# A change to a kernel

A Trainium2 kernel in Tile. Each change is traced through the code before it is run; then its result is given, and at the end why.

## The inputs

From the reference program:

~~~python
D_MODEL = 1024
BATCH = 1
SEQ = 1024
DEPTH = 1
GRID_W = 64
HEAD_DIM = 64
NA_HEADS = 8
NA_KH_MAX = 8
NA_KW = 16
NA_WIDTH = NA_HEADS * HEAD_DIM
SWA_Q_HEADS = 8
SWA_KV_HEADS = 2
SWA_WINDOW = 128
SWA_BLOCK = 128
SWA_Q_WIDTH = SWA_Q_HEADS * HEAD_DIM
SWA_KV_WIDTH = SWA_KV_HEADS * HEAD_DIM
ROPE_THETA = 500000.0
ROPE_DIM = HEAD_DIM // 4
D_FF = 4 * D_MODEL
IN_WIDTH = 3 * NA_WIDTH + SWA_Q_WIDTH + 2 * SWA_KV_WIDTH + 2 * D_MODEL
IN_SPLITS = [
    NA_WIDTH,
    2 * NA_WIDTH,
    3 * NA_WIDTH,
    3 * NA_WIDTH + SWA_Q_WIDTH,
    3 * NA_WIDTH + SWA_Q_WIDTH + SWA_KV_WIDTH,
    3 * NA_WIDTH + SWA_Q_WIDTH + 2 * SWA_KV_WIDTH,
    3 * NA_WIDTH + SWA_Q_WIDTH + 2 * SWA_KV_WIDTH + D_MODEL,
]
DEEPNORM_ALPHA = (2.0 * DEPTH) ** 0.25
DEEPNORM_BETA = (8.0 * DEPTH) ** -0.25
LN_EPS = 1e-5
MASK_VALUE = -1e30
kernel_name = "hybrid_natten_swa_gated_deepnorm_encoder"
_drawn_inputs = setup_inputs
def setup_inputs(seed: int = 0) -> dict:
    key = jax.random.key(seed)
    ks = jax.random.split(key, 24)
    f32 = jnp.float32
    beta = DEEPNORM_BETA
    def nrm(k, shape, scale):
        return jax.random.normal(k, shape, f32) * scale
    col_scale = jnp.concatenate([
        jnp.ones((2 * NA_WIDTH,), f32), jnp.full((NA_WIDTH,), beta, f32),
        jnp.ones((SWA_Q_WIDTH + SWA_KV_WIDTH,), f32), jnp.full((SWA_KV_WIDTH,), beta, f32),
        jnp.ones((2 * D_MODEL,), f32)])
    w_in = nrm(ks[1], (DEPTH, D_MODEL, IN_WIDTH), D_MODEL ** -0.5) * col_scale
    return {
        "x": jax.random.normal(ks[0], (BATCH, SEQ, D_MODEL), f32),
        "ln0_g": 1.0 + nrm(ks[2], (D_MODEL,), 0.05),
        "ln0_b": nrm(ks[3], (D_MODEL,), 0.02),
        "w_in": w_in,
        "b_in": nrm(ks[4], (DEPTH, IN_WIDTH), 0.02),
        "na_rpb": nrm(ks[5], (DEPTH, NA_HEADS, 2 * NA_KH_MAX - 1, 2 * NA_KW - 1), 0.1),
        "swa_sink": nrm(ks[6], (DEPTH, SWA_Q_HEADS), 0.5),
        "w_branch_na": nrm(ks[7], (DEPTH, NA_WIDTH, D_MODEL), NA_WIDTH ** -0.5 * beta),
        "w_branch_swa": nrm(ks[8], (DEPTH, SWA_Q_WIDTH, D_MODEL), SWA_Q_WIDTH ** -0.5 * beta),
        "w_out": nrm(ks[9], (DEPTH, D_MODEL, D_MODEL), D_MODEL ** -0.5 * beta),
        "b_out": nrm(ks[10], (DEPTH, D_MODEL), 0.02),
        "ln1_g": 1.0 + nrm(ks[11], (DEPTH, D_MODEL), 0.05),
        "ln1_b": nrm(ks[12], (DEPTH, D_MODEL), 0.02),
        "w_ff1": nrm(ks[13], (DEPTH, D_MODEL, D_FF), D_MODEL ** -0.5 * beta),
        "b_ff1": nrm(ks[14], (DEPTH, D_FF), 0.02),
        "w_ff2": nrm(ks[15], (DEPTH, D_FF, D_MODEL), D_FF ** -0.5 * beta),
        "b_ff2": nrm(ks[16], (DEPTH, D_MODEL), 0.02),
        "ln2_g": 1.0 + nrm(ks[17], (DEPTH, D_MODEL), 0.05),
        "ln2_b": nrm(ks[18], (DEPTH, D_MODEL), 0.02),
    }
def setup_inputs(seed=0):
    import zlib
    import numpy as np
    out = dict(_drawn_inputs(seed))
    spreads = {}
    factors = {'ln0_b': 2.981,
     'b_in': 8.0,
     'na_rpb': 8.0,
     'swa_sink': 8.0,
     'w_branch_na': 3.9,
     'w_branch_swa': 5.052,
     'w_out': 3.07,
     'b_out': 3.455,
     'ln1_b': 2.88,
     'b_ff1': 6.77,
     'b_ff2': 3.496,
     'ln2_b': 2.908}
    for name, (base, spread) in spreads.items():
        noise = np.random.default_rng([zlib.crc32(name.encode()), seed]).standard_normal(out[name].shape)
        drawn = base * np.exp(spread * noise) if base else spread * noise
        out[name] = __import__('jax').numpy.asarray(drawn.astype(out[name].dtype))
    for name, factor in factors.items():
        out[name] = (out[name] * factor).astype(out[name].dtype)
    return out
~~~

## The kernel

This version passes the check below.

~~~python
import math
from contextlib import ExitStack
import numpy as np
import concourse.bass as bass
import concourse.tile as tile
from concourse import mybir
from concourse._compat import with_exitstack
F32 = mybir.dt.float32
F32R = mybir.dt.float32r
AF = mybir.ActivationFunctionType
ALU = mybir.AluOpType
P = 128
D = 1024
S = 1024
NK = D // P
GW = 64
ROWS = S // GW
NCG = 8
DFF = 4096
ALPHA = 2.0 ** 0.25
EPS = 1e-5
NEG = -1e30
C_QK = 0
C_V = 8
C_QB = 12
C_KB = 16
C_VB = 17
C_G = 18
C_F1 = 34
C_G1 = 66
C_B1 = 74
C_G0 = 82
C_B0 = 90
N_PAR = 98
N_AHEAD = 4
D_W = 8, 12
D_NA = 4
D_ROPE = 4, 20, 8
LAG = 3
LAG2 = 2
LO_ON = (3, 5, 7), (1, 3, 5, 7)
W_LO=1,
W_HI=0,
ST0=2
NO_DVE = ()
NO0=4
N_GATES = (2,), (3,), (4,), (), (5, 6, 7)
SPLIT = .25, .45
W_ON = 'v'
CNT = 48, 72
N_PRE = 188
TAIL = 16
TC = {}
MANUAL = {mybir.EngineType.PE, mybir.EngineType.Activation, mybir.EngineType.DVE, mybir.EngineType.Pool,
          mybir.EngineType.SP}
PSB = dict(mm=2, s=2, t=2, o=2)
SWAP = [(i + 8) % 16 if i < 16 else i for i in range(32)]
@with_exitstack
def encoder_block(ctx, tc, x, w_in, w_na, w_swa, w_out, w_ff1, w_ff2, par, rows, rpbp, sink,
                  ident_d, masks_d, rope_d, out):
    nc = tc.nc
    PE, ACT, DVE, POOL = nc.tensor, nc.scalar, nc.vector, nc.gpsimd
    def b32(ap):
        return ap.bitcast(F32)
    cp = ctx.enter_context(tc.tile_pool(name="const", bufs=1))
    r3p = ctx.enter_context(tc.tile_pool(name="r3p", bufs=1))
    r1p = ctx.enter_context(tc.tile_pool(name="r1p", bufs=1))
    wp = ctx.enter_context(tc.tile_pool(name="wp", bufs=3))
    pp = ctx.enter_context(tc.tile_pool(name="pp", bufs=2, space=bass.MemoryType.PSUM))
    dp = ctx.enter_context(tc.tile_pool(name="dp", bufs=1, space=bass.MemoryType.DRAM))
    pstags = ("mm", "s", "t", "o")
    def psum(tag):
        return pp.tile([P, 512], F32, tag=tag, name=f"ps_{tag}", bufs=PSB[tag])
    ident = cp.tile([P, P], F32, name="ident")
    nc.sync.dma_start(ident, ident_d)
    prm = cp.tile([P, N_PAR], F32, name="prm")
    nc.scalar.dma_start(prm, par)
    snk = cp.tile([P, 2, 8], F32, name="snk")
    nc.scalar.dma_start(snk[:, 0, :], sink.partition_broadcast(P))
    mhalf = cp.tile([P, 1], F32, name="mhalf")
    POOL.memset(mhalf, -0.5)
    def row_bc(i):
        return rows[i].partition_broadcast(P)
    xn0_d = dp.tile([NCG, P, D], F32, name="xn0_d")
    xn1_d = dp.tile([NCG, P, D], F32, name="xn1_d")
    sg_d = dp.tile([N_AHEAD, 2, 2, P, 512], F32, name="sg_d")
    e_d = dp.tile([8, 8, 31, 24], F32, name="e_d")
    xv = x.rearrange("(g t) d -> g t d", g=NCG)
    ov = out.rearrange("(g t) d -> g t d", g=NCG)
    def ln_stats(z, pool, tag):
        st = pool.tile([P, 2, 6], F32, tag=tag + "st", name="st", bufs=2)
        mv = pool.tile([P, 4], F32, tag=tag + "mv", name="mv", bufs=3)
        for i in range(2):
            DVE.bn_stats(out=st[:, i, :], in_=z[:, i * 512:(i + 1) * 512])
        DVE.bn_aggr(out=mv[:, 0:2], in_=st)
        DVE.tensor_scalar(out=mv[:, 2:3], in0=mv[:, 1:2], scalar1=EPS, scalar2=None, op0=ALU.add)
        POOL.tensor_tensor(out=mv[:, 3:4], in0=mv[:, 2:3], in1=mhalf, op=ALU.pow)
        return mv
    n_w = [0, 2]
    def w_pair(shape=(P, 8, P)):
        i = n_w[0] % n_w[1]
        n_w[0] += 1
        return [wp.tile(list(shape), F32R, tag=f"{t}{i}", name=t, bufs=1) for t in ("whi", "wlo")]
    W_ENG = dict(v=DVE, p=POOL)[W_ON]
    def dma_w(srcs):
        raw = wp.tile([P, 8, P], F32, tag="raw", name="raw", bufs=2)
        for k0, nk, c0, ncol, src in srcs:
            nc.sync.dma_start(raw[:, k0:k0 + nk, c0:c0 + ncol], src.rearrange("(k p) c -> p k c", p=P))
        return raw
    def load_w(srcs):
        return split_w(dma_w(srcs))
    def split_w(raw):
        hi, lo = w_pair()
        ACT.copy(hi, raw)
        DVE.tensor_tensor(out=lo, in0=raw, in1=b32(hi), op=ALU.subtract)
        return hi, lo
    hT = r1p.tile([P, 2, NK, S], F32R, tag="r1", name="hT")
    ln = r3p.tile([P, 8, D], F32, tag="r3", name="ln")
    actx = ExitStack()
    ap = actx.enter_context(tc.tile_pool(name="ap", bufs=2, reuse_waits="tile"))
    def normalise(z, mv):
        POOL.tensor_scalar(out=mv[:, 2:3], in0=mv[:, 0:1], scalar1=mv[:, 3:4], scalar2=-1.0,
                           op0=ALU.mult, op1=ALU.mult)
        ACT.activation(z, z, AF.Identity, bias=mv[:, 2:3], scale=mv[:, 3:4])
    def ln0_load(half):
        for g in range(half * 4, half * 4 + 4):
            nc.sync.dma_start(ln[:, g, :], xv[g])
    ln_mv = {}
    def ln0_stats(g):
        mv = ln_mv[g] = ln_stats(ln[:, g, :], cp, "l0")
        POOL.tensor_scalar(out=mv[:, 2:3], in0=mv[:, 0:1], scalar1=mv[:, 3:4], scalar2=-1.0,
                           op0=ALU.mult, op1=ALU.mult)
    def ln0_norm(g, on_dve=False):
        z, mv = ln[:, g, :], ln_mv[g]
        if on_dve:
            DVE.tensor_scalar(out=z, in0=z, scalar1=mv[:, 0:1], scalar2=mv[:, 3:4], op0=ALU.subtract, op1=ALU.mult)
        else:
            ACT.activation(z, z, AF.Identity, bias=mv[:, 2:3], scale=mv[:, 3:4])
    ln_ps = {}
    def ln0_bank(half, k):
        ln_ps[half, k] = psum(("t", "s", "o")[(half * NK + k) % 3])
    def ln0_t(half, k, g):
        PE.transpose(ln_ps[half, k][:, g * P:(g + 1) * P], ln[:, half * 4 + g, k * P:(k + 1) * P], ident)
    def ln0_turn(half, k):
        cs = slice(half * 512, (half + 1) * 512)
        ps = ln_ps[half, k]
        tag = ("vt", "pth", "x2", "ptl")[k % 4]
        t = ap.tile([P, 512], F32, tag=tag, name="t", bufs=2 if tag[0] == "p" else 1)
        ACT.activation(t, ps, AF.Identity, bias=prm[:, C_B0 + k:C_B0 + k + 1], scale=prm[:, C_G0 + k:C_G0 + k + 1])
        DVE.tensor_copy(hT[:, 0, k, cs], t)
        (POOL if k in LO_ON[half] else DVE).tensor_tensor(out=hT[:, 1, k, cs], in0=t, in1=b32(hT[:, 0, k, cs]),
                                               op=ALU.subtract)
    def h_perm(part, k, half):
        return hT[:, part, k, half * 512:(half + 1) * 512]
    def h_nat(part, k, half):
        return hT[:, part, k, :].rearrange("p (g r c) -> p r g c", g=NCG, c=8)[:, half * 8:(half + 1) * 8]
    def gemm3(ps, w, act, nk=NK, k0=0, first=True, last=True):
        hi, lo = w
        for k in range(nk):
            f, l = first and k == 0, last and k == nk - 1
            PE.matmul(ps, hi[:, k0 + k, :], act(0, k), start=f, stop=False)
            PE.matmul(ps, hi[:, k0 + k, :], act(1, k), start=False, stop=False)
            PE.matmul(ps, lo[:, k0 + k, :], act(0, k), start=False, stop=l)
    def gemm3_steps(ps, w, act):
        hi, lo = w[:2]
        for k in range(NK):
            for i, (a, b) in enumerate(((hi, 0), (hi, 1), (lo, 0))):
                yield
                PE.matmul(ps, a[:, k, :], act(b, k), start=(k == 0 and i == 0), stop=(k == NK - 1 and i == 2))
    later = []
    def defer(*fns, pe=False):
        later.append([fns[0], fns[1:], pe])
    def flush(pe=True):
        for e in list(later):
            if e[0] <= 0 and (pe or not e[2]):
                later.remove(e)
                e[1][0]()
                if e[1][1:]:
                    defer(*e[1][1:])
    def proj_v(w, bias, hsel, store):
        vv = ap.tile([P, 8, 2, 2, 64], F32R, tag="vv", name="vv")
        store.append(vv)
        for half in range(2):
            ps = psum("mm")
            yield from gemm3_steps(ps, w, lambda part, k: hsel(part, k, half))
            vt = ap.tile([P, 512], F32, tag="vt", name="vt", bufs=1)
            ACT.activation(vt, ps, AF.Identity, bias=bias, scale=1.0)
            def turn(vt=vt, half=half):
                pt = psum("t")
                for i in range(4):
                    PE.transpose(pt[:, i * P:(i + 1) * P], vt[:, i * P:(i + 1) * P], ident)
                pv = pt.rearrange("p (g h f) -> p g h f", g=4, h=2)
                hh = vv[:, half * 4:half * 4 + 4, :, 0, :]
                ACT.copy(hh, pv)
                DVE.tensor_tensor(out=vv[:, half * 4:half * 4 + 4, :, 1, :], in0=pv, in1=b32(hh), op=ALU.subtract)
            defer(8, turn, pe=True)
    def cols(c0):
        return [(0, 8, 0, P, w_in[:, c0:c0 + P])]
    def cols_na(h):
        return [(0, 8, 0, 64, w_in[:, h * 64:(h + 1) * 64]),
                (0, 8, 64, 64, w_in[:, 512 + h * 64:512 + (h + 1) * 64])]
    def proj_na_qk(h, w, store):
        q = ap.tile([P, S], F32R, tag="q", name="q", bufs=3)
        kh = ap.tile([P, S], F32R, tag="kh", name="kh")
        kl = ap.tile([P, S], F32R, tag="kl", name="kl")
        store.append((q, kh, kl))
        bq, bk = prm[0:64, C_QK + h:C_QK + h + 1], prm[64:P, C_QK + h:C_QK + h + 1]
        for half in range(2):
            cs = slice(half * 512, (half + 1) * 512)
            ps = psum("mm")
            yield from gemm3_steps(ps, w, lambda part, k: h_perm(part, k, half))
            def evac(cs=cs, ps=ps):
                ACT.activation(q[0:64, cs], ps[0:64, :], AF.Identity, bias=bq, scale=1.0)
                ACT.activation(kh[64:P, cs], ps[64:P, :], AF.Identity, bias=bk, scale=1.0)
                ACT.activation(kh[0:64, cs], ps[64:P, :], AF.Identity, bias=bk, scale=1.0)
            def evac2(cs=cs, ps=ps):
                DVE.scalar_tensor_tensor(out=q[64:P, cs], in0=ps[0:64, :], scalar=bq, in1=b32(q[0:64, cs]),
                                         op0=ALU.add, op1=ALU.subtract)
                DVE.scalar_tensor_tensor(out=kl[64:P, cs], in0=ps[64:P, :], scalar=bk, in1=b32(kh[64:P, cs]),
                                         op0=ALU.add, op1=ALU.subtract)
                DVE.tensor_copy(kl[0:64, cs], b32(kl[64:P, cs]))
            defer(0, evac, D_NA, evac2)
    mk = ap.tile([P, 640], F32, tag="mk", name="mk", bufs=1)
    bd = ap.tile([P, 384], F32, tag="x1", name="bd")
    rt = ap.tile([P, 2, S], F32, tag="vv", name="rt")
    def na_bias(h):
        tb = ap.tile([P, 16, 3, 8], F32, tag="x2", name="tb", bufs=1)
        for r in range(16):
            nc.sync.dma_start(tb[r * 8:(r + 1) * 8].rearrange("p a g c -> p a (g c)"),
                              e_d[h, :, 15 - r:31 - r, :])
        POOL.tensor_scalar(out=tb, in0=tb, scalar1=8.0, scalar2=None, op0=ALU.mult)
        bm = ap.tile([P, 896], F32, tag="x1", name="bm")
        for o, g0, n, m in ((0, 0, 3, mk[:, 0:384]), (384, 1, 2, mk[:, 384:640]), (640, 0, 2, mk[:, 384:640])):
            for g in range(n):
                POOL.tensor_tensor(
                    out=bm[:, o + g * P:o + (g + 1) * P].rearrange("p (a c) -> p a c", c=8),
                    in0=tb[:, :, g0 + g, :],
                    in1=m[:, g * P:(g + 1) * P].rearrange("p (a c) -> p a c", c=8), op=ALU.add)
        def bias_of(j):
            return bm[:, 384:640] if j == 0 else bm[:, 640:896] if j == 7 else bm[:, 0:384]
        return bias_of
    n_rope = [0]
    def rope(ps, bias, half, then):
        cs = slice(half * 512, (half + 1) * 512)
        b = []
        def evac():
            tag = ("x2", "wlo2")[n_rope[0] % 2]
            n_rope[0] += 1
            b.append((ap if tag == "x2" else wp).tile([P, 512], F32, tag=tag, name="qf", bufs=1))
            ACT.activation(b[0], ps, AF.Identity, bias=bias, scale=1.0)
        def turn():
            qf = b[0]
            qs = ap.tile([P, 512], F32, tag="vt", name="qs", bufs=1)
            DVE.stream_shuffle(qs, qf, SWAP)
            POOL.tensor_tensor(out=qf, in0=qf, in1=rt[:, 0, cs], op=ALU.mult)
            POOL.tensor_tensor(out=qs, in0=qs, in1=rt[:, 1, cs], op=ALU.mult)
            POOL.tensor_tensor(out=qf, in0=qf, in1=qs, op=ALU.add)
        hi, lo = then
        defer(0, evac, D_ROPE[0], turn, D_ROPE[1], lambda: hi(b[0]), D_ROPE[2], lambda: lo(b[0]))
    def proj_swa_k(w, store):
        khs = [ap.tile([P, S], F32R, tag="kh", name="kh") for _ in range(2)]
        kls = [ap.tile([P, S], F32R, tag="kl", name="kl") for _ in range(2)]
        store.append((khs, kls))
        for half in range(2):
            cs = slice(half * 512, (half + 1) * 512)
            ps = psum("mm")
            yield from gemm3_steps(ps, w, lambda part, k: h_nat(part, k, half))
            def hi(kf, cs=cs):
                for i in range(2):
                    a, b = slice(i * 64, i * 64 + 64), slice(64 - i * 64, 128 - i * 64)
                    ACT.copy(khs[i][a, cs], kf[a])
                    ACT.copy(khs[i][b, cs], kf[a])
            def lo(kf, cs=cs):
                for i in range(2):
                    a, b = slice(i * 64, i * 64 + 64), slice(64 - i * 64, 128 - i * 64)
                    DVE.tensor_tensor(out=kls[i][a, cs], in0=kf[a], in1=b32(khs[i][a, cs]), op=ALU.subtract)
                    DVE.tensor_copy(kls[i][b, cs], b32(kls[i][a, cs]))
            rope(ps, prm[:, C_KB:C_KB + 1], half, (hi, lo))
    def proj_swa_q(hp, w, store):
        qs = [ap.tile([P, S], F32R, tag="q", name="q", bufs=3) for _ in range(2)]
        store.extend(qs)
        for half in range(2):
            cs = slice(half * 512, (half + 1) * 512)
            ps = psum("mm")
            yield from gemm3_steps(ps, w, lambda part, k: h_nat(part, k, half))
            def hi(qf, cs=cs):
                for i in range(2):
                    a = slice(i * 64, i * 64 + 64)
                    ACT.copy(qs[i][a, cs], qf[a])
            def lo(qf, cs=cs):
                for i in range(2):
                    a, b = slice(i * 64, i * 64 + 64), slice(64 - i * 64, 128 - i * 64)
                    DVE.tensor_tensor(out=qs[i][b, cs], in0=qf[a], in1=b32(qs[i][a, cs]), op=ALU.subtract)
            rope(ps, prm[:, C_QB + hp:C_QB + hp + 1], half, (hi, lo))
    def band(j):
        return bd[:, 128:384] if j == 0 else bd[:, 0:256] if j == 7 else bd
    def gate_w(gi, f):
        return cols(2304 + gi * D + f * P)
    def gate_half(i, w, half):
        f, gi = 8 - N_AHEAD + i // 2, i % 2
        ps = psum("mm")
        yield from gemm3_steps(ps, w, lambda part, k: h_perm(part, k, half))
        def evac():
            s_ = wp.tile([P, 512], F32, tag="wlo2" if i == 1 else "whi2", name="sa", bufs=1)
            ACT.activation(s_, ps, AF.Identity, bias=prm[:, C_G + gi * 8 + f:C_G + gi * 8 + f + 1], scale=1.0)
            nc.sync.dma_start(sg_d[i // 2, gi, half], s_)
        defer(0, evac)
    def gate_ahead(i):
        def both(w):
            yield from gate_half(i, w, 0)
            yield from gate_half(i, w, 1)
        return gate_w(i % 2, 8 - N_AHEAD + i // 2), both
    def blocks(todo):
        todo = list(todo)
        got = {}
        def fetch(j):
            raw = dma_w(todo[j][0])
            def split_hi():
                if j not in got:
                    got[j] = w_pair()
                    ACT.copy(got[j][0], raw)
            def split_lo():
                if len(got[j]) == 2:
                    got[j].append(0)
                    W_ENG.tensor_tensor(out=got[j][1], in0=raw, in1=b32(got[j][0]), op=ALU.subtract)
            def both():
                split_hi()
                split_lo()
            defer(D_W[0], split_hi, D_W[1], split_lo)
            return both
        force = {0: fetch(0)}
        yield
        for j, (_, run) in enumerate(todo):
            force[j]()
            if j + 1 < len(todo):
                force[j + 1] = fetch(j + 1)
            yield from run(got[j])
    swa_kv, swa_v, swa_q, na_qk, na_v = [], [], [], [], []
    class Head:
        def __init__(self, n):
            self.n = n
            self.pairs = {}
        def get(self):
            n = self.n
            if n < 8:
                khs, kls = swa_kv[0]
                return (swa_q[n], khs[n // 4], kls[n // 4]), swa_v[0], n // 4, band, n, 4 + n // 2, (n % 2) * 64
            h = n - 8
            return na_qk[h], na_v[h // 2], h % 2, na_bias_of[h], None, h // 2, (h % 2) * 64
    na_bias_of = {}
    heads = [Head(n) for n in range(16)]
    def part_a(s):
        hd, t = heads[s // 4], s % 4
        (q, kh, kl), _, _, bias_of, sink_h, _, _ = hd.get()
        st = ap.tile([P, 8], F32, tag="st", name="st", bufs=4)
        pns = []
        for i in range(2):
            j = 2 * t + i
            c0, c1 = max(j - 1, 0), min(j + 2, 8)
            n = (c1 - c0) * P
            ps = psum("s")
            PE.matmul(ps[:, :n], q[:, j * P:(j + 1) * P], kh[:, c0 * P:c1 * P], start=True, stop=False)
            PE.matmul(ps[:, :n], q[:, j * P:(j + 1) * P], kl[:, c0 * P:c1 * P], start=False, stop=True)
            p = ap.tile([P, 384], F32, tag="ss", name="ss", bufs=6)
            DVE.tensor_tensor_reduce(out=p[:, :n], in0=ps[:, :n], in1=bias_of(j), scale=1.0, scalar=NEG,
                                     op0=ALU.add, op1=ALU.max, accum_out=st[:, i:i + 1])
            pns.append((p, n, c0))
        if sink_h is None:
            DVE.tensor_scalar(out=st[:, 2:4], in0=st[:, 0:2], scalar1=-0.125, scalar2=None, op0=ALU.mult)
        else:
            DVE.tensor_scalar(out=st[:, 2:4], in0=st[:, 0:2], scalar1=snk[:, 1, sink_h:sink_h + 1],
                              scalar2=-0.125, op0=ALU.max, op1=ALU.mult)
        hd.pairs[t] = pns, st
    def part_e(s):
        if s >= 64:
            return
        hd, t = heads[s // 4], s % 4
        pns, st = hd.pairs[t]
        sink_h = hd.get()[4]
        for i in range(2):
            p, n, c0 = pns[i]
            ACT.activation(p[:, :n], p[:, :n], AF.Exp, bias=st[:, 2 + i:3 + i], scale=0.125,
                           accum_out=st[:, 4 + i:5 + i])
        if sink_h is not None:
            ACT.activation(st[:, 6:8], st[:, 2:4], AF.Exp, bias=snk[:, 0, sink_h:sink_h + 1], scale=1.0)
    def part_a2(s):
        if s >= 64:
            return
        hd, t = heads[s // 4], s % 4
        pns, st = hd.pairs[t]
        sink_h = hd.get()[4]
        if sink_h is not None:
            DVE.tensor_tensor(out=st[:, 4:6], in0=st[:, 4:6], in1=st[:, 6:8], op=ALU.add)
        DVE.reciprocal(out=st[:, 6:8], in_=st[:, 4:6])
        for i in range(2):
            p, n, c0 = pns[i]
            DVE.tensor_scalar(out=p[:, :n], in0=p[:, :n], scalar1=st[:, 6 + i:7 + i], scalar2=None, op0=ALU.mult)
    def part_b(s, between):
        hd, t = heads[s // 4], s % 4
        pns = hd.pairs[t][0]
        order = []
        for c in range(max(2 * t - 1, 0), min(2 * t + 3, 8)):
            for i in range(2):
                if abs(2 * t + i - c) <= 1:
                    order.append((c, i))
        pth = ap.tile([P, 6, P], F32R, tag="pth", name="pth")
        ptl = ap.tile([P, 6, P], F32R, tag="ptl", name="ptl")
        cut = 3 if order[0][0] == 2 * t - 1 else 2
        pts = []
        for a, b in ((0, cut), (cut, len(order))):
            pt = psum("t")
            for u in range(a, b):
                c, i = order[u]
                p, n, c0 = pns[i]
                PE.transpose(pt[:, (u - a) * P:(u - a + 1) * P], p[:, (c - c0) * P:(c - c0 + 1) * P], ident)
            pts.append((a, b, pt[:, :(b - a) * P].rearrange("p (u f) -> p u f", f=P)))
        for a, b, pv in pts:
            ACT.copy(pth[:, a:b, :], pv)
        between()
        for a, b, pv in pts:
            DVE.tensor_tensor(out=ptl[:, a:b, :], in0=pv, in1=b32(pth[:, a:b, :]), op=ALU.subtract)
        hd.pairs[t] = order, pth, ptl
    def part_c(s):
        hd, t = heads[s // 4], s % 4
        order, pth, ptl = hd.pairs[t]
        _, vv, vi, _, _, o_chunk, o_row = hd.get()
        if t % 2 == 0:
            hd.po = psum("o")
        po = hd.po
        runs = []
        for u, (c, i) in enumerate(order):
            if runs and runs[-1][0] == c:
                runs[-1][2] += 1
            else:
                runs.append([c, u, 1, i])
        runs.sort(key=lambda r: -r[2])
        cols_ = (t % 2) * 256
        nmm = 0
        for c, u, w, i in runs:
            cc = slice(cols_ + i * P, cols_ + (i + w) * P)
            vs = vv[:, c, vi, :, :].rearrange("p a f -> p (a f)")
            main = (po[:, cc], vs, pth[:, u:u + w, :].rearrange("p u f -> p (u f)"))
            corr = (po[0:64, cc], vs[:, 0:64], ptl[:, u:u + w, :].rearrange("p u f -> p (u f)"))
            nmm += 1
            lastrun = nmm == len(runs)
            for m in ((corr, main) if lastrun else (main, corr)):
                PE.matmul(*m, start=(nmm == 1 and m is main), stop=(lastrun and m is main))
        if t % 2 == 1:
            oo = oT[o_row:o_row + 64, o_chunk, (t // 2) * 512:(t // 2 + 1) * 512]
            ACT.copy(oo, po[64:P, :])
            DVE.tensor_tensor(out=oo, in0=po[0:64, :], in1=oo, op=ALU.add)
    def fills():
        def na_v_of(hp):
            return (cols(1024 + hp * P),
                    lambda w: proj_v(w, prm[:, C_V + hp:C_V + hp + 1], h_perm, na_v))
        def na_qk_of(h):
            return cols_na(h), lambda w: proj_na_qk(h, w, na_qk)
        def swa_q_of(hp):
            return cols(1536 + hp * P), lambda w: proj_swa_q(hp, w, swa_q)
        yield cols(2048), lambda w: proj_swa_k(w, swa_kv)
        yield cols(2176), lambda w: proj_v(w, prm[:, C_VB:C_VB + 1], h_nat, swa_v)
        yield swa_q_of(0)
        for i in range(3):
            for j in N_GATES[i]:
                yield gate_ahead(j)
            yield swa_q_of(i + 1)
        for j in N_GATES[3]:
            yield gate_ahead(j)
        yield na_v_of(0)
        yield na_qk_of(0)
        for h in range(1, 8):
            yield na_qk_of(h)
            if h % 2 == 1 and h < 7:
                yield na_v_of(h // 2 + 1)
        for j in N_GATES[4]:
            yield gate_ahead(j)
    with tc.manual_schedule(engines=MANUAL):
        ln0_load(0)
        raws = [dma_w(gate_w(i, 8 - N_AHEAD)) for i in range(2)]
        ln0_load(1)
        for g in range(4):
            ln0_stats(g)
            ln0_norm(g, g == 3)
            for k in range(6):
                if g == 0:
                    ln0_bank(0, k)
                if g < 3:
                    ln0_t(0, k, g)
        ws = [w_pair(), w_pair()]
        def split(i):
            (ACT.copy if i in W_HI else DVE.tensor_copy)(ws[i][0], raws[i])
            (POOL if i in W_LO else DVE).tensor_tensor(out=ws[i][1], in0=raws[i], in1=b32(ws[i][0]), op=ALU.subtract)
        split(0)
        DVE.tensor_scalar(out=snk[:, 1, :], in0=snk[:, 0, :], scalar1=8.0, scalar2=None, op0=ALU.mult)
        fill = blocks(fills())
        def pump(n):
            for _ in range(n):
                if next(fill, "end") == "end":
                    for e in later:
                        e[0] = 0
                    flush()
                    return
                for e in later:
                    e[0] -= 1
        next(fill)
        nc.sync.dma_start(rt, rope_d)
        nc.sync.dma_start(bd, masks_d[:, 640:1024])
        nc.sync.dma_start(mk, masks_d[:, 0:640])
        gates = [[gate_half(i, w, half) for i, w in enumerate(ws)] for half in range(2)]
        LAGS = ((0, 0), LAG), ((0, 1), LAG + LAG2), ((1, 0), LAG)
        for i in range(2 * NK + LAG):
            if i < 2 * NK:
                h, k = i // NK, i % NK
                if i >= 6:
                    ln0_bank(h, k)
                for g in range(0 if i >= 6 else 3, 4):
                    ln0_t(h, k, g)
                ln0_turn(h, k)
            if i == 0:
                split(1)
            if ST0 <= i < ST0 + 4:
                ln0_stats(4 + i - ST0)
            if NO0 <= i < NO0 + 4:
                ln0_norm(4 + i - NO0, i - NO0 in NO_DVE)
            for (h, w), lag in LAGS:
                j = i - lag - h * NK
                if 0 <= j < NK:
                    if j == 0:
                        next(gates[h][w])
                    for _ in range(3):
                        next(gates[h][w], None)
            flush()
        for e in later:
            e[0] = 0
        flush()
        for _ in gates[1][1]:
            pass
        next(fill)
        def steps(s, n):
            part = [int(n * SPLIT[0]), int(n * SPLIT[1])]
            part.append(n - sum(part))
            if 0 <= s + 1 < 64:
                part_a2(s + 1)
            if s + 2 < 64:
                part_a(s + 2)
            pump(part[0])
            if 0 <= s < 64:
                part_b(s, lambda: part_e(s + 2))
            elif s < 0:
                part_e(s + 2)
            flush(False)
            pump(part[1])
            if s >= 1:
                part_c(s - 1)
            flush()
            pump(part[2])
        for n in range(0, N_PRE, 4):
            pump(4)
            flush()
            if n % 12 == 0 and n < 96:
                nc.sync.dma_start(xn0_d[n // 12], ln[:, n // 12, :])
                nc.sync.dma_start(e_d[:, n // 12, :, :], rpbp[:, :, 7 - n // 12:31 - n // 12])
        oT = r3p.tile([P, 8, S], F32, tag="r3", name="oT")
        counts = [CNT[0]] * 8 + [CNT[1]] * 8
        for H in range(16):
            if H >= 7 and H - 7 < 8:
                na_bias_of[H - 7] = na_bias(H - 7)
            for i in range(4):
                steps(4 * H - 2 + i, counts[H] // 4)
        for s in range(62, 65):
            steps(s, TAIL)
        pump(1000)
    actx.close()
    n_w[:] = [0, 3]
    r2p = ctx.enter_context(tc.tile_pool(name="r2p", bufs=1, reuse_waits="tile"))
    oS = r2p.tile([P, 2, 8, S], F32R, tag="r2", name="oS")
    mctx = ExitStack()
    mp = mctx.enter_context(tc.tile_pool(name="mp", bufs=2, reuse_waits="tile"))
    for c in range(8):
        ACT.copy(oS[:, 0, c, :], oT[:, c, :])
        DVE.tensor_tensor(out=oS[:, 1, c, :], in0=oT[:, c, :], in1=b32(oS[:, 0, c, :]), op=ALU.subtract)
    mx = r3p.tile([P, 8, S], F32, tag="r3", name="mx")
    def o_na(part, k, half):
        return oS[:, part, k, half * 512:(half + 1) * 512]
    def o_swa(part, k, half):
        return oS[:, part, 4 + k, :].rearrange("p (r g c) -> p g r c", g=NCG, c=8)[:, half * 4:half * 4 + 4]
    def branch_w(f):
        fs = slice(f * P, (f + 1) * P)
        return load_w([(0, 4, 0, P, w_na[:, fs]), (4, 4, 0, P, w_swa[:, fs])])
    wbs = {}
    for f in range(8):
        sg = []
        for gi in range(2):
            w = load_w(gate_w(gi, f)) if f < 8 - N_AHEAD else None
            for half in range(2):
                s_ = mp.tile([P, 512], F32, tag=f"sg{gi}", name="sg")
                sg.append(s_)
                if w is None:
                    nc.sync.dma_start(s_, sg_d[f - 8 + N_AHEAD, gi, half])
                    ACT.activation(s_, s_, AF.Sigmoid)
                    continue
                ps = psum(pstags[gi])
                gemm3(ps, w, lambda part, k: h_perm(part, k, half))
                ACT.activation(s_, ps, AF.Sigmoid, bias=prm[:, C_G + gi * 8 + f:C_G + gi * 8 + f + 1], scale=1.0)
        for i in (f, f + 1):
            if i not in wbs and (i == f or 8 - N_AHEAD <= i < 8):
                wbs[i] = branch_w(i)
        wb = wbs[f]
        for half in range(2):
            pa = psum("t")
            gemm3(pa, wb, lambda part, k: o_na(part, k, half), nk=4)
            DVE.tensor_tensor(out=sg[half], in0=pa, in1=sg[half], op=ALU.mult)
            pb = psum("o")
            gemm3(pb, wb, lambda part, k: o_swa(part, k, half), nk=4, k0=4)
            DVE.tensor_tensor(out=sg[2 + half], in0=pb, in1=sg[2 + half], op=ALU.mult)
            POOL.tensor_tensor(out=mx[:, f, half * 512:(half + 1) * 512], in0=sg[half], in1=sg[2 + half], op=ALU.add)
    mctx.close()
    wo = r1p.tile([P, 2, NK, D], F32R, tag="r1", name="wo")
    for k in range(NK):
        raw = wp.tile([P, D], F32, tag="raw", name="raw", bufs=2)
        nc.sync.dma_start(raw, w_out[k * P:(k + 1) * P, :])
        ACT.copy(wo[:, 0, k, :], raw)
        DVE.tensor_tensor(out=wo[:, 1, k, :], in0=raw, in1=b32(wo[:, 0, k, :]), op=ALU.subtract)
    h1T = r2p.tile([P, 2, NK, S], F32R, tag="r2", name="h1T")
    octx = ExitStack()
    op_ = octx.enter_context(tc.tile_pool(name="op", bufs=3, reuse_waits="tile"))
    r0 = wp.tile([P, D], F32, tag="raw", name="r0", bufs=2)
    nc.scalar.dma_start(r0, row_bc(0))
    r1 = wp.tile([P, D], F32, tag="raw", name="r1", bufs=2)
    nc.scalar.dma_start(r1, row_bc(1))
    r2 = op_.tile([P, D], F32, tag="z", name="r2")
    nc.scalar.dma_start(r2, row_bc(2))
    DVE.tensor_scalar(out=r0, in0=r0, scalar1=ALPHA, scalar2=None, op0=ALU.mult)
    DVE.scalar_tensor_tensor(out=r1, in0=r1, scalar=ALPHA, in1=r2, op0=ALU.mult, op1=ALU.add)
    for grp in ((0, 1), (2, 3), (4, 5), (6, 7)):
        zs = []
        for g in grp:
            z = op_.tile([P, D], F32, tag="z", name="z")
            zs.append(z)
            nc.sync.dma_start(z, xn0_d[g])
            DVE.tensor_tensor(out=z, in0=z, in1=r0, op=ALU.mult)
            for n in range(2):
                ns = slice(n * 512, (n + 1) * 512)
                POOL.tensor_tensor(out=z[:, ns], in0=z[:, ns], in1=r1[:, ns], op=ALU.add)
            mh, ml = w_pair()
            src = mx[:, :, g * P:(g + 1) * P]
            ACT.copy(mh, src)
            DVE.tensor_tensor(out=ml, in0=src, in1=b32(mh), op=ALU.subtract)
            for n in range(2):
                ps = psum(pstags[n])
                ns = slice(n * 512, (n + 1) * 512)
                for k in range(NK):
                    PE.matmul(ps, mh[:, k, :], wo[:, 0, k, ns], start=(k == 0), stop=False)
                    PE.matmul(ps, mh[:, k, :], wo[:, 1, k, ns], start=False, stop=False)
                    PE.matmul(ps, ml[:, k, :], wo[:, 0, k, ns], start=False, stop=(k == NK - 1))
                DVE.tensor_tensor(out=z[:, ns], in0=ps, in1=z[:, ns], op=ALU.add)
            normalise(z, ln_stats(z, cp, "l0"))
            nc.scalar.dma_start(xn1_d[g], z)
        ng = len(grp)
        nk = 4 // ng
        ts_ = slice(grp[0] * P, (grp[0] + ng) * P)
        for q in range(NK // nk):
            ps = psum(("t", "o")[q % 2])
            for k in range(nk):
                for i in range(ng):
                    kk = nk * q + k
                    PE.transpose(ps[:, (ng * k + i) * P:(ng * k + i + 1) * P], zs[i][:, kk * P:(kk + 1) * P], ident)
            pv = ps.rearrange("p (k t) -> p k t", k=nk)
            for k in range(nk):
                kk = nk * q + k
                ACT.activation(pv[:, k, :], pv[:, k, :], AF.Identity,
                               bias=prm[:, C_B1 + kk:C_B1 + kk + 1], scale=prm[:, C_G1 + kk:C_G1 + kk + 1])
            hh = h1T[:, 0, nk * q:nk * (q + 1), ts_]
            DVE.tensor_copy(hh, pv)
            DVE.tensor_tensor(out=h1T[:, 1, nk * q:nk * (q + 1), ts_], in0=pv, in1=b32(hh), op=ALU.subtract)
    octx.close()
    fctx = ctx
    fp = fctx.enter_context(tc.tile_pool(name="fp", bufs=1, reuse_waits="tile"))
    acc = r3p.tile([P, NCG, D], F32, tag="r3", name="acc")
    fw = r1p.tile([P, 16, D], F32R, tag="r1", name="fw")
    ra = fp.tile([P, D], F32, name="ra")
    rb = fp.tile([P, D], F32, name="rb")
    nfc = DFF // P
    def h1(part, k, half):
        return h1T[:, part, k, half * 512:(half + 1) * 512]
    def ff1(c):
        raw = wp.tile([P, 8, P], F32, tag="raw", name="raw", bufs=2)
        nc.sync.dma_start(raw, w_ff1[:, c * P:(c + 1) * P].rearrange("(k p) c -> p k c", p=P))
        if c < 2:
            hi, lo = split_w(raw)
        else:
            s0 = 2 * (c % 4)
            hi = fw[:, s0, :].rearrange("p (k c) -> p k c", k=8)
            lo = fw[:, s0 + 1, :].rearrange("p (k c) -> p k c", k=8)
            ACT.copy(hi, raw)
            DVE.tensor_tensor(out=lo, in0=raw, in1=b32(hi), op=ALU.subtract)
        if c < 2:
            uh, ul = fw[:, 12 + 2 * c, :], fw[:, 13 + 2 * c, :]
        elif c < nfc - 2:
            uh, ul = w_pair((P, S))
        else:
            s1 = 4 * (c - nfc + 2) // 2
            uh, ul = fw[:, s1, :], fw[:, s1 + 1, :]
        us[c] = uh, ul
        def half_step(half):
            cs = slice(half * 512, (half + 1) * 512)
            ps = psum("mm")
            gemm3(ps, (hi, lo), lambda part, k: h1(part, k, half))
            u = fp.tile([P, 512], F32, tag="u", name="u", bufs=3)
            ACT.activation(u, ps, AF.Relu, bias=prm[:, C_F1 + c:C_F1 + c + 1], scale=1.0)
            DVE.tensor_tensor(out=u, in0=u, in1=u, op=ALU.mult)
            ACT.copy(uh[:, cs], u)
            DVE.tensor_tensor(out=ul[:, cs], in0=u, in1=b32(uh[:, cs]), op=ALU.subtract)
        return half_step
    def ff1s(*cc):
        steps = [ff1(c) for c in cc]
        for half in range(2):
            for st in steps:
                st(half)
    def ff2w(c):
        raw = wp.tile([P, D], F32, tag="raw", name="raw", bufs=2)
        nc.sync.dma_start(raw, w_ff2[c * P:(c + 1) * P, :])
        s0 = 8 + 2 * (c % 4)
        ACT.copy(fw[:, s0, :], raw)
        DVE.tensor_tensor(out=fw[:, s0 + 1, :], in0=raw, in1=b32(fw[:, s0, :]), op=ALU.subtract)
        return fw[:, s0, :], fw[:, s0 + 1, :]
    for i, t in enumerate((ra, rb)):
        nc.scalar.dma_start(t, row_bc(3 + i))
    DVE.tensor_scalar(out=ra, in0=ra, scalar1=ALPHA, scalar2=None, op0=ALU.mult)
    for n in range(2):
        ns = slice(n * 512, (n + 1) * 512)
        t = fp.tile([P, 512], F32, tag="u", name="rc", bufs=3)
        nc.scalar.dma_start(t, rows[5, ns].partition_broadcast(P))
        DVE.scalar_tensor_tensor(out=rb[:, ns], in0=rb[:, ns], scalar=ALPHA, in1=t, op0=ALU.mult, op1=ALU.add)
    def acc_init(g):
        nc.scalar.dma_start(acc[:, g, :], xn1_d[g])
        DVE.tensor_tensor(out=acc[:, g, :], in0=acc[:, g, :], in1=ra, op=ALU.mult)
        for n in range(2):
            ns = slice(n * 512, (n + 1) * 512)
            POOL.tensor_tensor(out=acc[:, g, ns], in0=acc[:, g, ns], in1=rb[:, ns], op=ALU.add)
    def finish_stats(g):
        st = cp.tile([P, 2, 6], F32, tag="l0st", name="st", bufs=2)
        mv = cp.tile([P, 4], F32, tag="l0mv", name="mv", bufs=3)
        def half(n):
            DVE.bn_stats(out=st[:, n, :], in_=acc[:, g, n * 512:(n + 1) * 512])
        def both():
            DVE.bn_aggr(out=mv[:, 0:2], in_=st)
            DVE.tensor_scalar(out=mv[:, 2:3], in0=mv[:, 1:2], scalar1=EPS, scalar2=None, op0=ALU.add)
            POOL.tensor_tensor(out=mv[:, 3:4], in0=mv[:, 2:3], in1=mhalf, op=ALU.pow)
        return mv, half, both
    def finish(g, mv):
        halves = [(acc[:, g, n * 512:(n + 1) * 512], slice(n * 512, (n + 1) * 512)) for n in range(2)]
        if g == NCG - 1:
            for zn, rn in halves:
                DVE.scalar_tensor_tensor(out=zn, in0=zn, scalar=mv[:, 0:1], in1=ra[:, rn],
                                         op0=ALU.subtract, op1=ALU.mult)
            for zn, rn in halves:
                DVE.scalar_tensor_tensor(out=zn, in0=zn, scalar=mv[:, 3:4], in1=rb[:, rn], op0=ALU.mult, op1=ALU.add)
                nc.sync.dma_start(ov[g][:, rn], zn)
            return
        POOL.tensor_scalar(out=mv[:, 2:3], in0=mv[:, 0:1], scalar1=mv[:, 3:4], scalar2=-1.0,
                           op0=ALU.mult, op1=ALU.mult)
        for zn, rn in halves:
            ACT.activation(zn, zn, AF.Identity, bias=mv[:, 2:3], scale=mv[:, 3:4])
        def rest():
            for zn, rn in halves:
                DVE.tensor_tensor(out=zn, in0=zn, in1=ra[:, rn], op=ALU.mult)
                POOL.tensor_tensor(out=zn, in0=zn, in1=rb[:, rn], op=ALU.add)
                nc.sync.dma_start(ov[g][:, rn], zn)
        return rest
    def ff2(cs, ws, last):
        rest = None
        for g in range(NCG):
            if cs[0] == 0 and g + 2 < NCG:
                acc_init(g + 2)
            gs = slice(g * P, (g + 1) * P)
            for n in range(2):
                ns = slice(n * 512, (n + 1) * 512)
                ps = psum(("s", "t", "o")[(2 * g + n) % 3])
                for i, c in enumerate(cs):
                    uh, ul = us[c]
                    wh, wl = ws[i]
                    PE.matmul(ps, uh[:, gs], wh[:, ns], start=(i == 0), stop=False)
                    PE.matmul(ps, uh[:, gs], wl[:, ns], start=False, stop=False)
                    PE.matmul(ps, ul[:, gs], wh[:, ns], start=False, stop=(i == len(cs) - 1))
                DVE.tensor_tensor(out=acc[:, g, ns], in0=ps, in1=acc[:, g, ns], op=ALU.add)
                if last:
                    if n == 0:
                        mv, half, both = finish_stats(g)
                    half(n)
                    if n == 0 and rest:
                        rest()
                    if n == 1:
                        both()
                        rest = finish(g, mv)
    us = {}
    ff1s(0, 1)
    for g in range(2):
        acc_init(g)
    for c in range(0, nfc - 4, 2):
        ws = [ff2w(c), ff2w(c + 1)]
        ff1s(c + 2)
        ff2((c, c + 1), ws, False)
        ff1s(c + 3)
    c = nfc - 4
    ff1s(c + 2, c + 3)
    ws = [ff2w(c + i) for i in range(4)]
    for i, t in enumerate((ra, rb)):
        nc.scalar.dma_start(t, row_bc(6 + i))
    with tc.manual_schedule(engines=MANUAL):
        ff2(range(c, c + 4), ws, True)
def _masks():
    r = np.arange(128) // 8
    c = np.arange(128) % 8
    rs = np.clip(r - 4, 0, 8)
    row_ok = (r[None, :] >= rs[:, None]) & (r[None, :] < rs[:, None] + 8)
    inner = []
    for g in range(3):
        d = 8 * (g - 1) + c[None, :] - c[:, None]
        inner.append(row_ok & (d >= -8) & (d <= 7))
    edge = [row_ok, row_ok]
    band = []
    i = np.arange(128)
    for g in range(3):
        d = 128 * (g - 1) + i[None, :] - i[:, None]
        band.append(np.abs(d) <= 128)
    ok = np.concatenate(inner + edge + band, axis=1)
    return np.where(ok, np.float32(0.0), np.float32(NEG)).astype(np.float32)
def _rope():
    rd = 16
    f = np.float32
    inv = np.power(f(500000.0), (-np.arange(0, rd, 2, dtype=f) / f(rd)).astype(f)).astype(f)
    ang = (np.arange(S, dtype=f)[:, None] * inv[None, :]).astype(f)
    cos, sin = np.cos(ang).astype(f), np.sin(ang).astype(f)
    t = np.zeros((128, 2, S), f)
    t[:, 0, :] = 1.0
    for h in (0, 64):
        for d in range(8):
            t[h + d, 0] = cos[:, d]
            t[h + 8 + d, 0] = cos[:, d]
            t[h + d, 1] = -sin[:, d]
            t[h + 8 + d, 1] = sin[:, d]
    return t
def kernel(**inputs):
    import concourse.bacc as _bacc
    from concourse.bass_utils import run_bass_kernel_spmd as _run
    a = {k: np.ascontiguousarray(np.asarray(v)) for k, v in inputs.items()}
    b_in = a["b_in"][0]
    qk = np.concatenate([b_in[0:512].reshape(8, 64).T, b_in[512:1024].reshape(8, 64).T], axis=0)
    par = np.concatenate([
        qk,
        b_in[1024:1536].reshape(4, 128).T,
        b_in[1536:2048].reshape(4, 128).T,
        b_in[2048:2176].reshape(1, 128).T,
        b_in[2176:2304].reshape(1, 128).T,
        b_in[2304:4352].reshape(16, 128).T,
        a["b_ff1"][0].reshape(32, 128).T,
        a["ln1_g"][0].reshape(8, 128).T,
        a["ln1_b"][0].reshape(8, 128).T,
        a["ln0_g"].reshape(8, 128).T,
        a["ln0_b"].reshape(8, 128).T,
    ], axis=1)
    rows = np.stack([a["ln0_g"], a["ln0_b"], a["b_out"][0], a["ln1_g"][0], a["ln1_b"][0], a["b_ff2"][0],
                     a["ln2_g"][0], a["ln2_b"][0]])
    rpbp = np.pad(a["na_rpb"][0], ((0, 0), (8, 8), (0, 0)))
    arrays = {
        "x": a["x"][0].reshape(ROWS, NCG, 8, D).transpose(1, 0, 2, 3).reshape(S, D), "w_in": a["w_in"][0], "w_na": a["w_branch_na"][0], "w_swa": a["w_branch_swa"][0],
        "w_out": a["w_out"][0], "w_ff1": a["w_ff1"][0], "w_ff2": a["w_ff2"][0],
        "par": par, "rows": rows, "rpbp": rpbp, "sink": a["swa_sink"][0],
        "ident": np.eye(128, dtype=np.float32), "masks": _masks(), "rope": _rope(),
    }
    arrays = {f"in_{k}": np.ascontiguousarray(v) for k, v in arrays.items()}
    nc = _bacc.Bacc("TRN2", target_bir_lowering=False, num_devices=1)
    args = [nc.dram_tensor(n, v.shape, mybir.dt.from_np(v.dtype), kind="ExternalInput").ap()
            for n, v in arrays.items()]
    o = nc.dram_tensor("out_0", (S, D), F32, kind="ExternalOutput").ap()
    with tile.TileContext(nc, **TC) as tc:
        encoder_block(tc, *args, o)
    r = _run(nc, [arrays], core_ids=[0])
    y = r.results[0]["out_0"].reshape(NCG, ROWS, 8, D).transpose(1, 0, 2, 3)
    return np.ascontiguousarray(y).reshape(1, S, D)
~~~

## The check

Each version is built for the chip and then run in the instruction-level simulator with its race detector on. The run must end, and the outputs must be finite and agree with the reference within bounds. A version can fail by a data race, a semaphore race, a deadlock, NaN or inf, wrong values, a read of memory that it has not written, or a refusal by the build. The simulator fills memory that was never written with NaN and refuses most reads of bytes that still belong to an earlier tile. Tile gives a tile its slot at its first write; tiles of one tag take their slots in the order in which the code first writes them, while other ready work may be reordered; a deadlock over slots is found when the kernel is built. The race detector takes semaphore waits and drains, with what follows from them, as order. Queue order serves between TensorE's matmuls and transposes, except in the row-tile case below; on another engine it does not order a compute instruction's write after an earlier compute instruction's read, whatever the distance. It also counts as data races, when nothing orders them, two engines on one PSUM bank and 32-partition quadrant, reads included; two matmuls from different row tiles of one tiling mode into one bank and quadrant; and two Pool instructions in which different Q7 cores both read or both write the same 16 partitions, the cores being counted from each operand's start partition. A wait on an engine's compute instruction covers its earlier compute instructions. Most reads of SBUF or PSUM bytes last written under another tensor's name are refused, padding included.

## Change 1, to the kernel above

~~~diff
--- before.py
+++ after.py
@@ -38,6 +38,7 @@
 D_ROPE = 4, 20, 8
 LAG = 3
 LAG2 = 2
+D_V = 8
 LO_ON = (3, 5, 7), (1, 3, 5, 7)
 W_LO=1,
 W_HI=0,
@@ -47,7 +48,7 @@
 N_GATES = (2,), (3,), (4,), (), (5, 6, 7)
 SPLIT = .25, .45
 W_ON = 'v'
-CNT = 48, 72
+CNT=52,68
 N_PRE = 188
 TAIL = 16
 TC = {}
@@ -193,7 +194,7 @@
                 hh = vv[:, half * 4:half * 4 + 4, :, 0, :]
                 ACT.copy(hh, pv)
                 DVE.tensor_tensor(out=vv[:, half * 4:half * 4 + 4, :, 1, :], in0=pv, in1=b32(hh), op=ALU.subtract)
-            defer(8, turn, pe=True)
+            defer(D_V, turn, pe=True)
     def cols(c0):
         return [(0, 8, 0, P, w_in[:, c0:c0 + P])]
     def cols_na(h):
@@ -632,55 +633,52 @@
     nc.scalar.dma_start(r2, row_bc(2))
     DVE.tensor_scalar(out=r0, in0=r0, scalar1=ALPHA, scalar2=None, op0=ALU.mult)
     DVE.scalar_tensor_tensor(out=r1, in0=r1, scalar=ALPHA, in1=r2, op0=ALU.mult, op1=ALU.add)
-    for grp in ((0, 1), (2, 3), (4, 5), (6, 7)):
-        zs = []
-        for g in grp:
-            z = op_.tile([P, D], F32, tag="z", name="z")
-            zs.append(z)
-            nc.sync.dma_start(z, xn0_d[g])
-            DVE.tensor_tensor(out=z, in0=z, in1=r0, op=ALU.mult)
-            for n in range(2):
-                ns = slice(n * 512, (n + 1) * 512)
-                POOL.tensor_tensor(out=z[:, ns], in0=z[:, ns], in1=r1[:, ns], op=ALU.add)
-            mh, ml = w_pair()
-            src = mx[:, :, g * P:(g + 1) * P]
-            ACT.copy(mh, src)
-            DVE.tensor_tensor(out=ml, in0=src, in1=b32(mh), op=ALU.subtract)
-            for n in range(2):
-                ps = psum(pstags[n])
-                ns = slice(n * 512, (n + 1) * 512)
-                for k in range(NK):
-                    PE.matmul(ps, mh[:, k, :], wo[:, 0, k, ns], start=(k == 0), stop=False)
-                    PE.matmul(ps, mh[:, k, :], wo[:, 1, k, ns], start=False, stop=False)
-                    PE.matmul(ps, ml[:, k, :], wo[:, 0, k, ns], start=False, stop=(k == NK - 1))
-                DVE.tensor_tensor(out=z[:, ns], in0=ps, in1=z[:, ns], op=ALU.add)
-            normalise(z, ln_stats(z, cp, "l0"))
-            nc.scalar.dma_start(xn1_d[g], z)
-        ng = len(grp)
-        nk = 4 // ng
-        ts_ = slice(grp[0] * P, (grp[0] + ng) * P)
-        for q in range(NK // nk):
+    zs = {}
+    def ln1_tile(g, between):
+        z = zs[g] = op_.tile([P, D], F32, tag="z", name="z")
+        nc.sync.dma_start(z, xn0_d[g])
+        DVE.tensor_tensor(out=z, in0=z, in1=r0, op=ALU.mult)
+        for n in range(2):
+            ns = slice(n * 512, (n + 1) * 512)
+            POOL.tensor_tensor(out=z[:, ns], in0=z[:, ns], in1=r1[:, ns], op=ALU.add)
+        mh, ml = w_pair()
+        src = mx[:, :, g * P:(g + 1) * P]
+        ACT.copy(mh, src)
+        DVE.tensor_tensor(out=ml, in0=src, in1=b32(mh), op=ALU.subtract)
+        for n in range(2):
+            ps = psum(pstags[n])
+            ns = slice(n * 512, (n + 1) * 512)
+            for k in range(NK):
+                PE.matmul(ps, mh[:, k, :], wo[:, 0, k, ns], start=(k == 0), stop=False)
+                PE.matmul(ps, mh[:, k, :], wo[:, 1, k, ns], start=False, stop=False)
+                PE.matmul(ps, ml[:, k, :], wo[:, 0, k, ns], start=False, stop=(k == NK - 1))
+            DVE.tensor_tensor(out=z[:, ns], in0=ps, in1=z[:, ns], op=ALU.add)
+            if n == 0:
+                between()
+        normalise(z, ln_stats(z, cp, "l0"))
+        nc.scalar.dma_start(xn1_d[g], z)
+    def ln1_turn(g):
+        ts_ = slice(g * P, (g + 2) * P)
+        for q in range(4):
             ps = psum(("t", "o")[q % 2])
-            for k in range(nk):
-                for i in range(ng):
-                    kk = nk * q + k
-                    PE.transpose(ps[:, (ng * k + i) * P:(ng * k + i + 1) * P], zs[i][:, kk * P:(kk + 1) * P], ident)
-            pv = ps.rearrange("p (k t) -> p k t", k=nk)
-            for k in range(nk):
-                kk = nk * q + k
+            for k in range(2):
+                for i in range(2):
+                    kk = 2 * q + k
+                    PE.transpose(ps[:, (2 * k + i) * P:(2 * k + i + 1) * P], zs[g + i][:, kk * P:(kk + 1) * P], ident)
+            pv = ps.rearrange("p (k t) -> p k t", k=2)
+            for k in range(2):
+                kk = 2 * q + k
                 ACT.activation(pv[:, k, :], pv[:, k, :], AF.Identity,
                                bias=prm[:, C_B1 + kk:C_B1 + kk + 1], scale=prm[:, C_G1 + kk:C_G1 + kk + 1])
-            hh = h1T[:, 0, nk * q:nk * (q + 1), ts_]
+            hh = h1T[:, 0, 2 * q:2 * q + 2, ts_]
             DVE.tensor_copy(hh, pv)
-            DVE.tensor_tensor(out=h1T[:, 1, nk * q:nk * (q + 1), ts_], in0=pv, in1=b32(hh), op=ALU.subtract)
-    octx.close()
-    fctx = ctx
-    fp = fctx.enter_context(tc.tile_pool(name="fp", bufs=1, reuse_waits="tile"))
-    acc = r3p.tile([P, NCG, D], F32, tag="r3", name="acc")
+            DVE.tensor_tensor(out=h1T[:, 1, 2 * q:2 * q + 2, ts_], in0=pv, in1=b32(hh), op=ALU.subtract)
+    with tc.manual_schedule(engines={mybir.EngineType.PE}):
+        for g in range(NCG):
+            ln1_tile(g, lambda: ln1_turn(g - 2) if g % 2 == 0 and g > 0 else None)
+    nfc = DFF // P
+    us = {}
     fw = r1p.tile([P, 16, D], F32R, tag="r1", name="fw")
-    ra = fp.tile([P, D], F32, name="ra")
-    rb = fp.tile([P, D], F32, name="rb")
-    nfc = DFF // P
     def h1(part, k, half):
         return h1T[:, part, k, half * 512:(half + 1) * 512]
     def ff1(c):
@@ -703,20 +701,32 @@
             uh, ul = fw[:, s1, :], fw[:, s1 + 1, :]
         us[c] = uh, ul
         def half_step(half):
-            cs = slice(half * 512, (half + 1) * 512)
             ps = psum("mm")
             gemm3(ps, (hi, lo), lambda part, k: h1(part, k, half))
+            return lambda: evac(half, ps)
+        def evac(half, ps):
+            cs = slice(half * 512, (half + 1) * 512)
             u = fp.tile([P, 512], F32, tag="u", name="u", bufs=3)
             ACT.activation(u, ps, AF.Relu, bias=prm[:, C_F1 + c:C_F1 + c + 1], scale=1.0)
             DVE.tensor_tensor(out=u, in0=u, in1=u, op=ALU.mult)
             ACT.copy(uh[:, cs], u)
             DVE.tensor_tensor(out=ul[:, cs], in0=u, in1=b32(uh[:, cs]), op=ALU.subtract)
         return half_step
+    with tc.manual_schedule(engines={mybir.EngineType.PE}):
+        first = [ff1(0), ff1(1)]
+        evac0 = first[0](0)
+        ln1_turn(6)
+    octx.close()
+    fctx = ctx
+    fp = fctx.enter_context(tc.tile_pool(name="fp", bufs=1, reuse_waits="tile"))
+    acc = r3p.tile([P, NCG, D], F32, tag="r3", name="acc")
+    ra = fp.tile([P, D], F32, name="ra")
+    rb = fp.tile([P, D], F32, name="rb")
     def ff1s(*cc):
         steps = [ff1(c) for c in cc]
         for half in range(2):
             for st in steps:
-                st(half)
+                st(half)()
     def ff2w(c):
         raw = wp.tile([P, D], F32, tag="raw", name="raw", bufs=2)
         nc.sync.dma_start(raw, w_ff2[c * P:(c + 1) * P, :])
@@ -793,8 +803,11 @@
                     if n == 1:
                         both()
                         rest = finish(g, mv)
-    us = {}
-    ff1s(0, 1)
+    with tc.manual_schedule(engines={mybir.EngineType.PE}):
+        evac0()
+        first[1](0)()
+        for st in first:
+            st(1)()
     for g in range(2):
         acc_init(g)
     for c in range(0, nfc - 4, 2):
~~~

### Trace

1. Hunks in order.
 - `D_V = 8` is a new constant.
 - `CNT=52,68` replaces `48, 72`. It alters where fill matmuls, `part_a/b/c` and deferred evacuations fall in the manual order. It touches tags `q`, `kh`, `kl`, `x2`, `vt` and PSUM `mm`, `s`, `t`, `o`.
 - `defer(D_V, turn, pe=True)` has the same value, 8.
 - The LN1 loop becomes `ln1_tile`/`ln1_turn` under PE manual order. It touches tag `z` (3 slots), `raw` (2), the three `w_pair` pairs, `h1T`, and PSUM `mm`/`s`/`t`/`o`.
 - `fw`, `us`, `h1` and `ff1` move up, and `half_step` returns its evacuation.
 - `first[0](0)` is issued before `ln1_turn(6)`. The pools `op` and `fp`, with `acc`, `ra` and `rb`, move after it.
 - The last hunk runs `evac0()` and the remaining first halves.

2. `D_V`: the name is module level and its value equals the old literal. This closes at once.

3. LN1 slots. `r2`, z0 and z1 fill the three `z` slots, and z2 takes `r2`'s after its use. At g=2 `between()` reads z0 and z1 before z3 is first written. At g=4 `ln1_turn(2)` reads z2 and z3, with z4 in the third slot. At g=6 the pattern repeats, and `ln1_turn(6)` reads z6 and z7. The lambda sees the current `g`, since it is called inside its own iteration. Three slots suffice.

4. Early FF1. `first[0](0)` reads `h1T` columns 0..511, which `ln1_turn(0)` and `ln1_turn(2)` write. Its `raw` tiles follow `r0`/`r1`, last read in `ln1_tile(7)`. Its accumulator is one `mm` bank, and the next `mm` user, `first[1](0)`, takes the other. `evac` uses `fp`, bound before `evac0()` runs. `fw` is first written in an evacuation, after the last read of `wo`. `st(1)` reads columns 512..1023, after `ln1_turn(6)`. Nothing fails here.

5. Now `CNT`. The total is unchanged: 8*48+8*72 = 960 and 8*52+8*68 = 960. The alignment is not. Each block takes 48 pumps, 24 per half. The two `next(fill)` calls put block 0 at its first yield, so block b starts at pump 48b. The order is: 0 swa_k, 1 swa_v, 2 q0, 3 gate, 4 q1, 5 gate, 6 q2, 7 gate, 8 q3, 9 na_v0, 10 na_qk0, 11 na_qk1, 12 na_v1, 13 na_qk2, 14 na_qk3. The pre-loop ends at pump 188. Step index k (s = k-2) starts at 188+13k for k < 32, formerly 188+12k. The parts are int(3.25)=3, int(5.85)=5 and 5, so flushes fall at start+3 and start+8.

6. Tag `q`, 3 slots. The tile of head n needs head n-3 finished, and head m's last `part_a` is at k = 4m+3.
 - q1 half 0 is done at 216: `evac` at 217, `turn` at 222, `hi` at 243. Head 0 is finished at 227.
 - q2 half 0 is done at 312, with `hi` at 347. Head 2 is finished at 331.
 - q3 half 0 is done at 408: `evac` 412, `turn` 417, `hi` 438. Head 4 is finished at k=19, start 435.
 - Head 6 is first read at 500, after q3's last `lo` at about 477.
 These all hold, the third narrowly.

7. Tags `kh` and `kl`, 2 slots each from `ap` with `bufs=2`. `khs[0]` serves heads 0..3 and `khs[1]` heads 4..7 (`khs[n // 4]`). na_qk0 (half 0 done at 504) takes the slot of `khs[0]`, finished at k=15, start 383. na_qk1 therefore needs `khs[1]`, last read by `part_a(31)` at k=31. Does its evacuation come before that read?
 - Old: half 0 of block 11 is done at 11*48+24 = 552, inside k=30 (start 548). The flush at 556 emits `evac`, and k=31 starts at 560. The wait on the slot spans only four pumps. No `part_b` lies between, so PE reaches `part_a(31)` without ACT.
 - New: 552 is the last pump of k=27 (539+13). The first flush after it is at 555 in k=28, `flush(False)`, and `evac` is not marked `pe`, so it is emitted there. `part_a(31)` is at k=31, start 188+403 = 591. The distance is now almost three steps.

8. Is a wait that long fatal? All five engines are in `MANUAL`, so each keeps the written order. ACT in `evac` writes `q` (head 6's part_a ended at 539, so that tile is available), then stops at `ACT.activation(kh[64:P, cs], ...)` until PE has run `part_a(31)`. PE is followed from there:
 - k=28 (s=26): `part_b(26)`'s ACT copies and `part_e(28)` were written before the flush, so they complete. `part_c(25)` runs.
 - k=29 (s=27): `part_a2(28)` runs, `part_a(29)` runs, and `part_b(27)` transposes into two `psum("t")` tiles, `cut` dividing them. Its `ACT.copy(pth[:, a:b, :], pv)` sits behind the stopped `kh` write, as does `part_e(29)`.
 - k=30 (s=28): `part_a2(29)` waits for `part_e(29)` and stops DVE. PE can still issue the matmuls of `part_a(30)`, since `part_a(29)`'s reductions precede `part_a2(29)` on DVE. Then `part_b(28)` needs a `t` bank. `PSB` gives `t=2`, and both belong to `part_b(27)`, unread by ACT.
 - k=31: `part_a(31)` stands behind `part_b(28)` on PE.
 The cycle is: ACT `kh` write → PE `part_a(31)` → PE `part_b(28)` → `t` bank → ACT copy of `part_b(27)` → ACT `kh` write.

9. Could another slot break the cycle? The other `kh` slot holds na_qk0's tile, first read by head 8 at k=32, later still. No `bufs=` overrides the default on that tag. The cycle stands.

10. Remaining places. na_qk3 (block 14) finishes half 0 at 696. Steps of H=9 now start at 672, 689, 706 and 723 with flushes at start+4 and +11, so `evac` comes at 700. Head 9's last `part_a` is at 723. Formerly 696 lay in the final pumps of the step ending at 698, where head 9's last `part_a` came before the flush. The same misalignment recurs, but is reached later.

11. Weighing: the LN1/FF1 reordering holds as far as traced. The retuned `CNT` makes the `kh` tile of na_qk1 wait for a read that needs ACT itself. The order is fixed on every engine, so this is certain on every schedule. It is expected to appear as a slot deadlock when the kernel is built.

Verdict before the run: it deadlocks (chance of passing: 5 in 100).

### Result

The version deadlocked.

~~~text
DeadlockException: Deadlock detected!
Tile bm_2697 (needed by I-2698, InstTensorTensor from kernel.py::236) is waiting for a slot of tag 'x1' of pool 'ap' (bufs=2); all of that tag's slots are held by bd_90, bm_2430.
Tile kh_2311 (needed by I-2476, InstActivation from kernel.py::215) is waiting for a slot of tag 'kh' (without tag= or offset=, a tile's tag is its name) of pool 'ap' (bufs=2); all of that tag's slots are held by kh_2091, kh_452.
Tile raw_2964 (needed by I-2965, InstDMACopy from kernel.py::109) is waiting for a slot of tag 'raw' (without tag= or offset=, a tile's tag is its name) of pool 'wp' (bufs=2); all of that tag's slots are held by raw_2553, raw_2791.
Tile ps_mm_2557 (needed by I-2558, InstMatmult from kernel.py::170) is waiting for a slot of tag 'mm' of pool 'pp' (bufs=2); all of that tag's slots are held by ps_mm_2313, ps_mm_2411.
If the tiles on a line above must be live at the same time, raise bufs= for their tag or give some of them another tag.
  line 890, in kernel: with tile.TileContext(nc, **TC) as tc:
~~~

## Trying a fix

Steps 7 and 8 found this: likely `kh_2311` is na_qk1's tile, `kh_452` is `khs[1]` awaiting `part_a(31)`, and `kh_2091` is na_qk0's. I-2476 thus stops ACT. `CNT=52,68` set it off; the repair must restore the evacuation's distance from that read.

~~~diff
--- before.py
+++ after.py
@@ -49,5 +49,5 @@
 SPLIT = .25, .45
 W_ON = 'v'
-CNT=52,68
+CNT = 48, 72
 N_PRE = 188
 TAIL = 16
~~~

With 12 pumps a step, na_qk1's evacuation is written at 556, just before `part_a(31)` at 560, with no `part_b` between them, and later heads regain the old alignment. The attention section then equals the passing version's, as `D_V` is 8. The risk lies in the LN1 and FF1 reordering, which the deadlock hid: three `z` slots, two `mm` banks and the late `fp` pool. Each wait recounted there points backwards, so passing is likely. Chance of passing: 88 in 100.

The patched version passed the check.

The pass confirms the lost spacing as the fault and leaves the LN1/FF1 reordering and the moved pools standing; the patched version was not run on a chip. The patch removes the cycle itself. It gives up the retuned counts, one part of the change. The place in step 10 goes with them, so nothing further needs mending. `D_V` keeps the old value.

## Why change 1 failed

The rule that decides the case comes from the code and the message: with every engine in `MANUAL`, a write that waits for a slot holds back all later work of its engine. The read that frees the slot must therefore not stand behind that work.

The first stop on PE is in the `mm` tag, of two banks. na_qk1 is fill block 11. Its half 0 ends at pump 552 but cannot leave its bank while ACT stands, and half 1 takes the other. The next `psum("mm")`, for na_v1's first matmul at pump 577 in k=29, stops PE before `part_a(31)` at 591. The `x1` wait follows, since `bd` is freed only after `part_a(31)`; the `raw` wait is likely a consequence too.

Before the change `part_a(31)` stood at 560, ahead of pump 577, and that protected these lines.

On a chip. The build stops while the instructions are being ordered, so no program exists and nothing reaches a chip.

The trace in hindsight. The verdict was right. Steps 7 and 8 decided it, naming the `kh` tile of na_qk1 that waits for `part_a(31)`.

Step 8 is false in "PE can still issue the matmuls of `part_a(30)`" and in its cycle through "PE `part_b(28)` → `t` bank". PE stops earlier, at pump 577 in k=29, because both `mm` banks hold na_qk1's halves. The message lists `mm` and no `t`.

Step 8 is also false in letting `part_c(25)`, `part_a2(28)` and `part_a(29)` run in full, and in stopping DVE only at `part_a2(29)`. The `ACT.copy(oo, po[64:P, :])` of `part_c(25)` is written after the stopped `kh` write, so DVE already stops in k=28 at the add that reads `oo`. Of `part_a(29)` only the matmuls run. Step 9's conclusion holds with that link exchanged.

Step 10's second misalignment recounts correctly: 700 against 723, formerly 702 after `part_a(39)`. The patched version has the old counts and so does not have it; its own deadlock was not run. The pass bears out steps 3 and 4: the LN1/FF1 reordering stands unchanged there.

To carry over. When a pump count per step changes under a manual order on the engines concerned, recompute for each deferred evacuation the step at which it is emitted, and compare it with the last read of the tile whose slot it takes. If the evacuation comes first, see whether the way to that read needs anything, such as a PSUM bank, that only the waiting engine can free or write.
